# A change to a kernel

A Trainium2 kernel in Tile. Each change is traced through the code before it is run; then its result is given, and at the end why.

## The inputs

From the reference program:

~~~python
D_MODEL = 1024
BATCH = 1
SEQ = 1024
DEPTH = 2
CHUNK = 64
N_META = 16
N_PAD = CHUNK - N_META
N_MIXERS = 2
RMS_EPS = 1e-6
L2_EPS = 1e-6
GDN_QK_HEADS = 8
GDN_V_HEADS = 16
GDN_HEAD_DIM = 128
GDN_CONV = 4
GDN_KEY_DIM = GDN_QK_HEADS * GDN_HEAD_DIM
GDN_VAL_DIM = GDN_V_HEADS * GDN_HEAD_DIM
GDN_QKV_DIM = 2 * GDN_KEY_DIM + GDN_VAL_DIM
GDN_IN = GDN_QKV_DIM + GDN_VAL_DIM + 2 * GDN_V_HEADS
ML_HEADS = 4
ML_QK_DIM = 128
ML_V_DIM = 256
ML_GATE_CAP = 15.0
ML_QK_TOT = ML_HEADS * ML_QK_DIM
ML_V_TOT = ML_HEADS * ML_V_DIM
ML_IN = 2 * ML_QK_TOT + 2 * ML_V_TOT + 2 * ML_HEADS
FFN_DIM = 2816
FFN_CONV = 3
N_GDN_LAYERS = (DEPTH + 1) // 2
N_ML_LAYERS = DEPTH // 2
kernel_name = "hybrid_gdn_mlstm_convffn_trunk"
_drawn_inputs = setup_inputs
def setup_inputs(seed: int = 0) -> dict:
    key = jax.random.key(seed)
    ks = jax.random.split(key, 20)
    f32 = jnp.float32
    nrm = lambda k, shape, s: jax.random.normal(k, shape, f32) * s
    x = nrm(ks[0], (BATCH, SEQ, D_MODEL), 1.0)
    meta_tokens = nrm(ks[1], (N_META, D_MODEL), 1.0)
    norm_w = 1.0 + nrm(ks[2], (DEPTH, 4, D_MODEL), 0.05)
    gdn_w_in = nrm(ks[3], (N_GDN_LAYERS, D_MODEL, GDN_IN), D_MODEL ** -0.5)
    gdn_conv_w = nrm(ks[4], (N_GDN_LAYERS, GDN_CONV, GDN_QKV_DIM), GDN_CONV ** -0.5)
    gdn_a_log = jnp.log(jax.random.uniform(ks[5], (N_GDN_LAYERS, GDN_V_HEADS), f32, 1.0, 16.0))
    dt = jnp.exp(jax.random.uniform(ks[6], (N_GDN_LAYERS, GDN_V_HEADS), f32, np.log(1e-3), np.log(1e-1)))
    gdn_dt_bias = dt + jnp.log(-jnp.expm1(-dt))
    gdn_norm_w = 1.0 + nrm(ks[7], (N_GDN_LAYERS, GDN_HEAD_DIM), 0.05)
    gdn_w_out = nrm(ks[8], (N_GDN_LAYERS, GDN_VAL_DIM, D_MODEL), GDN_VAL_DIM ** -0.5)
    ml_w_in = nrm(ks[9], (N_ML_LAYERS, D_MODEL, ML_IN), D_MODEL ** -0.5)
    ig_b = nrm(ks[10], (N_ML_LAYERS, ML_HEADS), 0.1)
    fg_b = jnp.linspace(3.0, 6.0, ML_HEADS, dtype=f32)[None] + nrm(ks[11], (N_ML_LAYERS, ML_HEADS), 0.1)
    ml_gate_b = jnp.concatenate([ig_b, fg_b], -1)
    ml_norm_w = 1.0 + nrm(ks[12], (N_ML_LAYERS, ML_V_TOT), 0.05)
    ml_w_out = nrm(ks[13], (N_ML_LAYERS, ML_V_TOT, D_MODEL), ML_V_TOT ** -0.5)
    ffn_w_up = nrm(ks[14], (DEPTH, D_MODEL, 2 * FFN_DIM), D_MODEL ** -0.5)
    ffn_conv_w = nrm(ks[15], (DEPTH, FFN_CONV, 2 * FFN_DIM), FFN_CONV ** -0.5)
    ffn_conv_b = nrm(ks[16], (DEPTH, 2 * FFN_DIM), 0.01)
    ffn_w_down = nrm(ks[17], (DEPTH, FFN_DIM, D_MODEL), FFN_DIM ** -0.5)
    return {"x": x, "meta_tokens": meta_tokens, "norm_w": norm_w,
            "gdn_w_in": gdn_w_in, "gdn_conv_w": gdn_conv_w, "gdn_a_log": gdn_a_log,
            "gdn_dt_bias": gdn_dt_bias, "gdn_norm_w": gdn_norm_w, "gdn_w_out": gdn_w_out,
            "ml_w_in": ml_w_in, "ml_gate_b": ml_gate_b, "ml_norm_w": ml_norm_w, "ml_w_out": ml_w_out,
            "ffn_w_up": ffn_w_up, "ffn_conv_w": ffn_conv_w, "ffn_conv_b": ffn_conv_b, "ffn_w_down": ffn_w_down}
def setup_inputs(seed=0):
    import zlib
    import numpy as np
    out = dict(_drawn_inputs(seed))
    spreads = {}
    factors = {'ffn_conv_b': 4.202}
    for name, (base, spread) in spreads.items():
        noise = np.random.default_rng([zlib.crc32(name.encode()), seed]).standard_normal(out[name].shape)
        drawn = base * np.exp(spread * noise) if base else spread * noise
        out[name] = __import__('jax').numpy.asarray(drawn.astype(out[name].dtype))
    for name, factor in factors.items():
        out[name] = (out[name] * factor).astype(out[name].dtype)
    return out
~~~

## The kernel

This version passes the check below. Parts that the changes do not touch are left out, as marked.

~~~python
from itertools import islice
import numpy as np
import concourse.bass as bass
import concourse.tile as tile
from concourse import mybir
from concourse.masks import make_identity
F32 = mybir.dt.float32
F32R = mybir.dt.float32r
F16 = mybir.dt.float16
AF = mybir.ActivationFunctionType
ALU = mybir.AluOpType
PSUM = bass.MemoryType.PSUM
DRAM = bass.MemoryType.DRAM
P = 128
D = 1024
KD = D // P
SEQ = 1024
NMETA = 16
NTOK = NMETA + SEQ
BS = 348
NB = 3
TP = NB * BS
CH = 116
NC_B = BS // CH
NCH = TP // CH
NQK = 8
NV = 16
GDN_COLS = 6176
GDN_T = 48
ML_H = 4
ML_T = 24
FFN = 2816
NF = FFN // P
EPS = 1e-6
LEVELS = (2, 4, 8, 16, 32, 64)
def weave(*parts):
    live = [[g, max(n, 1), 0] for g, n in parts]
    while live:
        p = min(live, key=lambda p: (p[2] + 0.5) / p[1])
        try:
            next(p[0])
            p[2] += 1
        except StopIteration:
            live.remove(p)
def run(g):
    for _ in g:
        pass
class Trunk:
    def __init__(self, tc, a):
        self.tc, self.nc, self.a = tc, tc.nc, a
    def page(self, tag, name, bufs, dt=F32):
        return self.pool.tile([P, BS], dt, tag=tag, name=name, bufs=bufs)
    def split_weights(self, src, name, km=None, cols=P):
        nc = self.nc
        n = km[0] * km[1] if km else KD
        hi = self.pw.tile([P, KD, P], F32R, tag="whi", name=f"whi_{name}")[:, :, :cols]
        lo = self.pw.tile([P, KD, P], F32R, tag="wlo", name=f"wlo_{name}")[:, :, :cols]
        half = n // 2
        for i in range(2):
            sl = slice(i * half, (i + 1) * half)
            raw = self.pw.tile([P, KD // 2, P], F32, tag="raw", name=f"raw_{name}_{i}", bufs=2)[:, :half, :cols]
            if km:
                kh = km[0] // 2
                nc.sync.dma_start(raw.rearrange("p (k m) c -> p k m c", k=kh), src[:, i * kh : (i + 1) * kh])
            else:
                nc.sync.dma_start(raw, src[:, sl])
            nc.scalar.copy(hi[:, sl], raw)
            nc.gpsimd.tensor_tensor(lo[:, sl], raw, hi[:, sl].bitcast(F32), ALU.subtract)
        return hi, lo
    def split_act(self, src, hi, lo, lo_engine=None):
        nc = self.nc
        nc.scalar.copy(hi, src)
        (lo_engine or nc.vector).tensor_tensor(lo, src, hi.bitcast(F32), ALU.subtract)
    def mm3(self, out, w, x, k0, start, stop):
        nc = self.nc
        nc.tensor.matmul(out, w[0], x[0], start=start, stop=False)
        nc.tensor.matmul(out, w[0], x[1], start=False, stop=False)
        nc.tensor.matmul(out, w[1], x[0], start=False, stop=stop)
    def project(self, w, b, name, rows=P):
        ps = self.ps.tile([P, 512], F32, tag="pj", name=f"pj_{name}_{b}", bufs=2)
        for k in range(KD):
            self.mm3(ps[:rows, :BS], (w[0][:, k, :], w[1][:, k, :]), self.x[b][k], k, k == 0, k == KD - 1)
        return ps[:rows, :BS]
    def rstd(self, ps, scale, eps, name, tag="rs", bufs=2):
        nc = self.nc
        t = self.page(tag, f"rs_{name}", bufs)
        nc.scalar.activation(t, ps, AF.Ln, bias=self.const(eps), scale=scale)
        nc.scalar.activation(t, t, AF.Exp, scale=-0.5)
        return t
    def const(self, v):
        return self.consts[v]
    def scratch(self, name):
        return self.page("ast", name, 3)
    def feature_sum(self, pages, name):
        nc = self.nc
        ps = self.ps.tile([P, 512], F32, tag="sp", name=f"fs_{name}", bufs=2)
        for m in range(0, len(pages), 2):
            sq = [self.scratch(f"sq_{name}_{m + i}") for i in range(2)]
            for i in range(2):
                nc.scalar.activation(sq[i], pages[m + i], AF.Square)
            nc.gpsimd.tensor_tensor(sq[0], sq[0], sq[1], ALU.add)
            nc.tensor.matmul(ps[:, :BS], self.ones, sq[0], start=m == 0, stop=m + 2 == len(pages))
        return ps[:, :BS]
    def pre_norm(self, hs, b, row, name):
        nc = self.nc
        out = []
        for m in range(KD):
            hi = self.page("A", f"xh_{name}_{b}_{m}", 48, F32R)
            lo = self.page("A", f"xl_{name}_{b}_{m}", 48, F32R)
            w = self.nw[:, row, m : m + 1]
            nc.scalar.activation(hi, hs[m], AF.Copy, scale=w)
            nc.vector.scalar_tensor_tensor(lo, hs[m], w, hi.bitcast(F32), ALU.mult, ALU.subtract)
            out.append((hi, lo))
        return out, self.rstd(self.feature_sum(hs, f"{name}{b}"), 1.0 / D, EPS, f"{name}{b}", "rx", 3)
    def boundary(self, mix, b, post, pre, name):
        nc = self.nc
        hs = []
        for m in range(KD):
            h = self.fp.tile([P, BS], F32, tag="hs", name=f"hs_{name}_{b}_{m}", bufs=KD)
            nc.sync.dma_start(h, self.hs_src[b][m])
            hs.append(h)
        r = self.rstd(self.feature_sum(mix, f"o{name}{b}"), 1.0 / D, EPS, f"o{name}{b}")
        last = pre is None
        new_src = []
        for m in range(KD):
            nc.vector.scalar_tensor_tensor(mix[m], mix[m], self.nw[:, post, m : m + 1], r, ALU.mult, ALU.mult)
            (nc.vector if m % 2 else nc.gpsimd).tensor_tensor(hs[m], hs[m], mix[m], ALU.add)
            if last:
                t0 = max(NMETA - b * BS, 0)
                t1 = min(NTOK - b * BS, BS)
                o0 = b * BS + t0 - NMETA
                nc.sync.dma_start(self.a["out"][m * P : (m + 1) * P, o0 : o0 + t1 - t0], hs[m][:, t0:t1])
            else:
                d = self.pd.tile([P, BS], F32, tag=f"hs_{name}_{b}_{m}", name=f"hsd_{name}_{b}_{m}", bufs=1)
                nc.sync.dma_start(d, hs[m])
                new_src.append(d)
        if last:
            return None
        self.new_src.append(new_src)
        return self.pre_norm(hs, b, pre, name)
    def out_group(self, g, ks, last, w, inputs, acc, name, post, pre, tag):
        nc = self.nc
        n = len(ks)
        def slab(mp):
            t = self.split_weights(
                w[ks[0] : ks[0] + n, :, 2 * mp : 2 * mp + 2, :].rearrange("k p m c -> p k m c"), f"{name}{g}_{mp}", (n, 2)
            )
            return t
        def unit(b, m, t):
            ps = self.ps.tile([P, 512], F32, tag="pj", name=f"op_{name}_{g}_{b}_{m}", bufs=2)
            for i, k in enumerate(ks):
                self.mm3(ps[:, :BS], (t[0][:, 2 * i + m % 2, :], t[1][:, 2 * i + m % 2, :]), inputs(k, b), i, i == 0, i == n - 1)
            if g == 0:
                acc[b][m] = self.page(tag, f"acc_{name}_{b}_{m}", self.bufs[tag])
                nc.vector.tensor_copy(acc[b][m], ps[:, :BS])
            else:
                with self.tc.high_priority(3000 if last else 0):
                    nc.vector.tensor_tensor(acc[b][m], acc[b][m], ps[:, :BS], ALU.add)
        slabs = [slab(mp) for mp in range(KD // 2)]
        if last:
            self.new_src, nxt = [], []
            ins = nc.scalar.preload_act_table_set("natural_log_exp_and_others")
            self.order(ins, self.last_act)
        for b in range(NB):
            for m in range(KD):
                unit(b, m, slabs[m // 2])
                yield
            if last:
                nxt.append(self.boundary(acc[b], b, post, pre, name))
        if last:
            self.hs_src = self.new_src
            self.x, self.r = zip(*nxt) if pre is not None else (None, None)
    def gate_rows(self, w, b, name):
        row = self.core.tile([P, BS], F32, tag="e", name=f"grow_{name}_{b}", bufs=3)[:32]
        self.nc.vector.tensor_tensor(row, self.project(w, b, f"g{name}", rows=32), self.r[b][:32], ALU.mult)
        return row
    def gates_columns(self, rows, name):
        nc = self.nc
        cols = self.core.tile([CH, BS], F32, tag="att", name=f"gcol_{name}", bufs=4)[:, : NCH * 32]
        pt = self.ps.tile([P, 512], F32, tag="sp", name=f"gt_{name}", bufs=2)
        for c in range(NCH):
            row = rows[c // NC_B][:, c % NC_B * CH : (c % NC_B + 1) * CH]
            nc.tensor.transpose(pt[:CH, c * 32 : (c + 1) * 32], row, self.ident[:32, :32])
        nc.vector.tensor_copy(cols, pt[:CH, : NCH * 32])
        return cols.rearrange("p (c g) -> p c g", g=32)
    def pair(self, n, name, tag="att"):
        t = self.core.tile([CH, BS], F32, tag=tag, name=name, bufs=4)
        return t[:, :n], t[:, n : 2 * n]
    def log1p_exp_neg_abs(self, x, u, z, z2, p):
        nc = self.nc
        nc.scalar.activation(u, x, AF.Abs)
        nc.scalar.activation(u, u, AF.Exp, scale=-1.0)
        nc.vector.tensor_scalar(z, u, 2.0, None, ALU.add)
        nc.vector.reciprocal(z, z)
# ... lines 195 to 202 left out
    def decay_tables(self, g, li, n, name):
        nc = self.nc
        w = n * NCH
        mk = lambda s, p=CH: self.tp.tile([p, n, NCH], F32, tag=f"dt_{s}", name=f"dt_{s}_{name}", bufs=1)
        f = lambda t: t.rearrange("p h c -> p (h c)")
        pg = self.ps.tile([P, 512], F32, tag="sp", name=f"cum_{name}", bufs=2)
        nc.tensor.matmul(pg[:CH, :w], self.tri, g, start=True, stop=True)
        G, s1, nE, kt, gt = mk("G"), mk("s1"), mk("nE"), mk("kt"), mk("gt", P)
        nc.vector.tensor_copy(f(G), pg[:CH, :w])
        pl = self.ps.tile([P, 512], F32, tag="sp", name=f"tot_{name}", bufs=2)
        nc.tensor.matmul(pl[:, :w], self.ones[:CH, :], g, start=True, stop=True)
        nc.scalar.activation(f(gt), pl[:, :w], AF.Exp)
        nc.vector.tensor_tensor(f(s1), li, f(G), ALU.subtract)
        nc.vector.tensor_tensor(f(kt), pl[:CH, :w], f(s1), ALU.add)
        nc.scalar.activation(f(kt), f(kt), AF.Exp)
# ... lines 218 to 220 left out
    def decay_block(self, tb, li, h, b, name, rows_bias=None):
        nc = self.nc
        pr = self.ps.tile([P, 512], F32, tag="sp", name=f"row_{name}", bufs=2)
# ... lines 224 to 226 left out
        eG = self.core.tile([P, BS], F32, tag="e", name=f"eG_{name}", bufs=3)
        nc.scalar.activation(eG, pr[:, :BS], AF.Exp)
        E = self.core.tile([CH, BS], F32, tag="e", name=f"E_{name}", bufs=3)
# ... lines 230 to 235 left out
    def score_block(self, lhs, rhs, mask, name):
        nc = self.nc
        ps = self.ps.tile([P, 512], F32, tag="sp", name=f"sc_{name}", bufs=2)
        for c in range(NC_B):
            sl = slice(c * CH, (c + 1) * CH)
            nc.tensor.matmul(ps[:CH, sl], lhs[:, sl], rhs[:, sl], start=True, stop=True)
        out = self.core.tile([CH, BS], F32, tag=f"sc_{name[:2]}", name=f"scs_{name}", bufs=1)
        v = lambda t: t.rearrange("p (c i) -> p c i", c=NC_B)
        nc.vector.tensor_tensor(v(out), v(ps[:CH, :BS]), mask.unsqueeze(1).broadcast_to([CH, NC_B, CH]), ALU.mult)
        return out
    def gdn_gates(self, rows):
        nc = self.nc
        cols = self.gates_columns(rows, "gdn")
        w = NV * NCH
        hc = lambda t: t.rearrange("p (h c) -> p h c", c=NCH)
        swap = lambda lo: cols[:, :, lo : lo + NV].rearrange("p c h -> p h c")
        bx, ax = self.pair(w, "gd_x")
        u, z = self.pair(w, "gd_u")
        z2, p = self.pair(w, "gd_p")
        g, _ = self.pair(w, "gd_g", "qd")
        lb = self.tp.tile([CH, NV, NCH], F32, tag="lb", name="gd_lb", bufs=1)
# ... lines 257 to 259 left out
        lbf = lb.rearrange("p h c -> p (h c)")
        nc.vector.scalar_tensor_tensor(lbf, bx, 0.0, p, ALU.min, ALU.subtract)
        self.log1p_exp_neg_abs(ax, u, z, z2, p)
        nc.vector.scalar_tensor_tensor(g, ax, 0.0, p, ALU.max, ALU.add)
        nc.vector.tensor_tensor(hc(g), hc(g), self.nea.unsqueeze(2).broadcast_to([CH, NV, NCH]), ALU.mult)
        return lb, self.decay_tables(g, lbf, NV, "gdn")
    def gdn(self):
# ... lines 267 to 271 left out
        tiles = lambda h: [h, NQK + h, 2 * NQK + 2 * h, 2 * NQK + 2 * h + 1, 32 + 2 * h, 32 + 2 * h + 1]
        def project(n):
            h, part = divmod(n, NB)
            if part < 2:
                if h + 1 < NQK:
                    t = tiles(h + 1)
                    yield from self.gdn_project(h + 1, t[2 * part : 2 * part + 2], 2 * part)
                    if part == 1:
                        self.burst([y for i in range(4) for y in self.pages_of[h + 1, i]], self.last, AF.Silu)
            elif h + 1 < NQK:
                yield from self.gdn_project(h + 1, tiles(h + 1)[4:], 4)
                self.burst([y for i in (4, 5) for y in self.pages_of[h + 1, i]], self.last, AF.Silu)
        wg = self.split_weights(a["gdn_gate_w"], "gdn_gates", None, 32)
        t0 = tiles(0)
        ws = [self.split_weights(a["gdn_w_in"][t], f"gi{t}") for t in t0[:3]]
        rows = []
        for b in range(NB):
            rows.append(self.gate_rows(wg, b, "gdn"))
            for i in range(3):
                self.gdn_unit(0, i, t0[i], ws[i], b)
        lb, tb = self.gdn_gates(rows)
        run(self.gdn_project(0, t0[3:4], 3))
        self.burst([y for i in range(4) for y in self.pages_of[0, i]], self.last, AF.Silu)
        def first():
            yield from self.gdn_project(0, tiles(0)[4:], 4)
            self.burst([y for i in (4, 5) for y in self.pages_of[0, i]], self.last, AF.Silu)
        weave((self.gdn_prepare(0, tb, lb), 13), (first(), 6))
        out = self.gdn_out([0, 1, 2])
        for n in range(n_all):
            parts = [(self.gdn_recur(n, tb), 15)]
            if n + 1 < n_all:
                parts.insert(0, (self.gdn_prepare(n + 1, tb, lb), 13))
            if n:
                parts.append((self.gdn_finish(n - 1), 2))
            parts.append((project(n), 6) if n < n_all - NB else (islice(out, 16), 16))
            weave(*parts)
        weave((self.gdn_finish(n_all - 1), 2), (out, 24))
    def conv(self, pool, ps, y, taps, bias, key, b, name, bufs):
        nc = self.nc
        K = taps.shape[1]
        u = pool.tile([P, K - 1 + BS], F32, tag="u", name=f"u_{name}", bufs=bufs)
        nc.vector.tensor_tensor(u[:, K - 1 :], ps, self.r[b], ALU.mult)
        old = self.tails.pop(key, None)
        if old is None:
            nc.gpsimd.memset(u[:, : K - 1], 0.0)
        else:
            nc.gpsimd.tensor_copy(u[:, : K - 1], old)
        if b < NB - 1:
            tail = pool.tile([P, K - 1], F32, tag="tail", name=f"tail_{name}", bufs=6)
            nc.gpsimd.tensor_copy(tail, u[:, BS:])
            self.tails[key] = tail
        nc.scalar.activation(y, u[:, K - 1 :], AF.Identity, scale=taps[:, K - 1 : K], bias=0.0 if bias is None else bias)
        for j in range(K - 2, -1, -1):
            ins = nc.vector.scalar_tensor_tensor(y, u[:, j : j + BS], taps[:, j : j + 1], y, ALU.mult, ALU.add)
        return ins
    def gdn_unit(self, h, i, t, w, b):
        nc = self.nc
        ps = self.project(w, b, f"gi{t}")
        y = self.page("C", f"gy_{t}_{b}", self.c_pages)
        self.pages_of.setdefault((h, i), []).append(y)
        if i >= 4:
            self.last = nc.vector.tensor_tensor(y, ps, self.r[b], ALU.mult)
        else:
            self.last = self.conv(self.core, ps, y, self.cw[:, t, :], None, t, b, f"g{t}_{b}", 2)
    def gdn_project(self, h, tiles, i0):
        for i, t in enumerate(tiles):
            w = self.split_weights(self.a["gdn_w_in"][t], f"gi{t}")
            for b in range(NB):
                self.gdn_unit(h, i0 + i, t, w, b)
                yield
    def burst(self, pages, after, func):
        tc, nc = self.tc, self.nc
        with tc.high_priority(100000):
            prev = after
            for y in pages:
                ins = nc.scalar.activation(y, y, func)
                self.order(ins, prev)
                prev = ins
            self.last_act = nc.scalar.preload_act_table_set("natural_log_exp_and_others")
            self.order(self.last_act, prev)
    def order(self, later, earlier):
        self.tc.add_manual_dep(
            later.ins,
            earlier.ins.name,
            mybir.DependencyInfo(mybir.DependencyClass.NoSync, mybir.DependencyReason.DATA),
            reason="issue order",
        )
    def gdn_prepare(self, n, tb, lb):
# ... lines 360 to 362 left out
        nm = f"{h}_{b}"
        ksq = self.scratch(f"ksq_{nm}")
        nc.scalar.activation(ksq, k, AF.Square)
        ps = self.ps.tile([P, 512], F32, tag="sp", name=f"kn_{nm}", bufs=2)
        nc.tensor.matmul(ps[:, :BS], self.ones, ksq, start=True, stop=True)
        rk = self.rstd(ps[:, :BS], 1.0, EPS, f"k{nm}")
        nc.vector.tensor_tensor(k, k, rk, ALU.mult)
        yield
# ... lines 371 to 374 left out
        at, qd, invs = [], [], []
        XT = [None, None]
        for i in range(2):
            vh = 2 * h + i
            E, eG = self.decay_block(tb, lb, vh, b, f"{vh}_{b}")
            invs.append(self.inverse(kk, E, f"{vh}_{b}", i, XT))
            next(invs[i])
            att = core.tile([CH, BS], F32, tag="att", name=f"att_{vh}_{b}", bufs=4)
            nc.gpsimd.tensor_tensor(att, qk, E, ALU.mult)
            at.append(att)
            qe = core.tile([P, BS], F32, tag="qd", name=f"qd_{vh}_{b}", bufs=4)
            nc.gpsimd.tensor_tensor(qe, q, eG, ALU.mult)
            qd.append(qe)
            yield
        while invs:
# ... lines 390 to 394 left out
    def gdn_recur(self, n, tb):
# ... lines 396 to 398 left out
        at, qd, XT = self.blocks[n]
# ... lines 400 to 403 left out
        def turn(c):
            cc = b * NC_B + c
            sl = slice(c * CH, (c + 1) * CH)
            kts[c] = core.tile([CH, 2, P], F32, tag="ktb", name=f"ktb_{nm}_{c}", bufs=2)
            vts[c] = core.tile([CH, 2, P], F32, tag="vt", name=f"vt_{nm}_{c}", bufs=2)
            pt = self.ps.tile([P, 512], F32, tag="sp", name=f"tr_{nm}_{c}", bufs=2)
            for i, t in enumerate((k, v0, v1)):
                nc.tensor.transpose(pt[:CH, i * P : (i + 1) * P], t[:, sl], self.ident)
            nc.scalar.copy(vts[c], pt[:CH, P : 3 * P].rearrange("p (i d) -> p i d", i=2))
            nc.vector.tensor_tensor(
                kts[c],
                pt[:CH, :P].unsqueeze(1).broadcast_to([CH, 2, P]),
                tb["kt"][:, 2 * h : 2 * h + 2, cc : cc + 1].broadcast_to([CH, 2, P]),
                ALU.mult,
            )
        o = core.tile([P, 2, BS], F32, tag="o", name=f"o_{nm}", bufs=2)
        def outputs(c, S, wv):
            sl = slice(c * CH, (c + 1) * CH)
            po = self.ps.tile([P, 512], F32, tag="sp", name=f"oc_{nm}_{c}", bufs=2)
            for i in range(2):
                os = po[:, i * CH : (i + 1) * CH]
                if S is not None:
                    nc.tensor.matmul(os, S[:, i, :], qd[i][:, sl], start=True, stop=False)
                nc.tensor.matmul(os, wv[:, i, :], at[i][:, sl], start=S is None, stop=True)
            nc.scalar.copy(o[:, :, sl], po[:, : 2 * CH].rearrange("p (i t) -> p i t", i=2))
        waiting = None
        turn(0); turn(1)
        yield
        for c in range(NC_B):
            S = self.S
            cc = b * NC_B + c
            sl = slice(c * CH, (c + 1) * CH)
            cn = f"{nm}_{c}"
            if S is None:
                r = [vts[c][:, i, :] for i in range(2)]
            else:
                ps = self.ps.tile([P, 512], F32, tag="sp", name=f"ks_{cn}", bufs=2)
                nc.tensor.matmul(ps[:CH, : 2 * P], k[:, sl], S.rearrange("p i d -> p (i d)"), start=True, stop=True)
                r = []
                for i in range(2):
                    rt = core.tile([CH, P], F32, tag=f"r{i}", name=f"r{i}_{cn}", bufs=1)
                    nc.vector.scalar_tensor_tensor(
                        rt, ps[:CH, i * P : (i + 1) * P], tb["nE"][:, 2 * h + i, cc : cc + 1], vts[c][:, i, :], ALU.mult, ALU.add
                    )
                    r.append(rt)
                yield
            pw = self.ps.tile([P, 512], F32, tag="sp", name=f"w_{cn}", bufs=2)
            for i in range(2):
                nc.tensor.matmul(pw[:CH, i * P : (i + 1) * P], XT[i][:, sl], r[i], start=True, stop=True)
            wv = core.tile([CH, 2, P], F32, tag="wv", name=f"wv_{cn}", bufs=2)
            nc.vector.tensor_copy(wv.rearrange("p i d -> p (i d)"), pw[:CH, : 2 * P])
            if c + 2 < NC_B:
                turn(c + 2)
            yield
            if cc < NCH - 1:
                pn = self.ps.tile([P, 512], F32, tag="sp", name=f"S_{cn}", bufs=2)
                for i in range(2):
                    nc.tensor.matmul(pn[:, i * P : (i + 1) * P], kts[c][:, i, :], wv[:, i, :], start=True, stop=True)
                Sn = core.tile([P, 2, P], F32, tag="S", name=f"St_{cn}", bufs=2)
                if S is None:
                    nc.vector.tensor_copy(Sn.rearrange("p i d -> p (i d)"), pn[:, : 2 * P])
                else:
                    for i in range(2):
                        nc.vector.scalar_tensor_tensor(
                            Sn[:, i, :], S[:, i, :], tb["gt"][:, 2 * h + i, cc : cc + 1], pn[:, i * P : (i + 1) * P], ALU.mult, ALU.add
# ... lines 469 to 477 left out
        qsq = core.tile([P, BS], F32, tag="qsq", name=f"qsq_{nm}", bufs=1)
        nc.scalar.activation(qsq, q, AF.Square, scale=float(np.sqrt(P * EPS * P)))
        self.blocks[n] = (o, qsq)
    def gdn_finish(self, n):
        h, b = divmod(n, NB)
        o, qsq = self.blocks.pop(n)
        for i in range(2):
            vh = 2 * h + i
            z = self.pages_of[h, 4 + i][b]
            self.finish_head([o[:, i, :]], [z], [self.gnw], qsq, vh, b, 1.28e-10, f"{vh}_{b}")
            yield
    def finish_head(self, os, zs, ws, extra, k0, b, eps, name):
# ... lines 490 to 492 left out
        for i, o in enumerate(os):
            sq = self.scratch(f"osq_{name}_{i}")
            nc.scalar.activation(sq, o, AF.Square)
            if acc is not None:
                nc.gpsimd.tensor_tensor(sq, sq, acc, ALU.add)
            acc = sq
        ps = self.ps.tile([P, 512], F32, tag="sp", name=f"on_{name}", bufs=2)
        nc.tensor.matmul(ps[:, :BS], self.ones, acc, start=True, stop=True)
        r = self.rstd(ps[:, :BS], 1.0 / (n * P), eps, f"on{name}")
        for i, o in enumerate(os):
            nc.vector.scalar_tensor_tensor(o, o, ws[i], r, ALU.mult, ALU.mult)
            y = self.scratch(f"gy_{name}_{i}")
            nc.gpsimd.tensor_tensor(y, o, zs[i], ALU.mult)
            d = self.pd.tile([P, BS], F32, tag=f"o_{self.sub}_{k0 + i}_{b}", name=f"od_{self.sub}_{k0 + i}_{b}", bufs=1)
            nc.sync.dma_start(d, y)
            self.o_src[k0 + i, b] = d
    def inverse(self, kk, E, name, par, out):
# ... lines 510 to 512 left out
        half = lambda tag, n, dt=F16: core.tile([CH, NC_B, CH], dt, tag=tag, name=f"{tag}_{name}", bufs=n)
# ... lines 514 to 516 left out
        A = core.tile([CH, BS], F32, tag="e", name=f"A_{name}", bufs=3)
        nc.gpsimd.tensor_tensor(A, kk, E, ALU.mult)
        nc.gpsimd.tensor_tensor(al, v3(A), ah, ALU.subtract)
        yield
        I, Ib = self.i16, self.i16.unsqueeze(1).broadcast_to([CH, NC_B, CH])
        X, Z = half("X", 2), half("Z", 2)
        bank = lambda tag, n: self.ps.tile([P, 512], F32, tag=tag, name=f"{tag}_{name}_{n}", bufs=2)[:CH]
# ... lines 524 to 573 left out
        R = half("l0", 2)
# ... lines 575 to 580 left out
        XT = core.tile([CH, BS], F32, tag="XT", name=f"XT_{name}", bufs=4)
        nc.scalar.copy(XT, pf[:, :BS])
        out[par] = XT
    def ml_gates(self, rows):
        nc = self.nc
        cols = self.gates_columns(rows, "ml")
        w = ML_H * NCH
        hc = lambda t: t.rearrange("p (h c) -> p h c", c=NCH)
        li = self.tp.tile([CH, ML_H, NCH], F32, tag="li", name="mg_li", bufs=1)
# ... lines 590 to 592 left out
        p, _ = self.pair(w, "mg_p")
        for t, lo in ((lif, 0), (lf, ML_H)):
            src = cols[:, :, lo : lo + ML_H].rearrange("p c h -> p h c")
            nc.vector.tensor_tensor(hc(t), src, self.mgb[:, lo : lo + ML_H].unsqueeze(2).broadcast_to([CH, ML_H, NCH]), ALU.add)
            nc.scalar.activation(t, t, AF.Tanh, scale=1.0 / 15.0)
            nc.vector.tensor_scalar(t, t, 15.0, None, ALU.mult)
        self.log1p_exp_neg_abs(lf, u, z, z2, p)
        nc.vector.scalar_tensor_tensor(lf, lf, 0.0, p, ALU.min, ALU.subtract)
        return li, self.decay_tables(lf, lif, ML_H, "ml")
    def mlstm(self):
# ... lines 603 to 606 left out
        tiles = lambda h: [h, ML_H + h, 8 + 2 * h, 9 + 2 * h, 16 + 2 * h, 17 + 2 * h]
        def project(n):
            h, part = divmod(n, NB)
            if h + 1 < ML_H:
                yield from self.ml_project(h + 1, tiles(h + 1)[2 * part : 2 * part + 2], 2 * part)
                if part == 2:
                    self.burst([y for i in (4, 5) for y in self.pages_of[h + 1, i]], self.last, AF.Sigmoid)
        def first():
            yield from self.ml_project(0, t0[4:], 4)
            self.burst([y for i in (4, 5) for y in self.pages_of[0, i]], self.last, AF.Sigmoid)
        wg = self.split_weights(a["ml_gate_w"], "ml_gates", None, 32)
        t0 = tiles(0)
        ws = [self.split_weights(a["ml_w_in"][t], f"mi{t}") for t in t0[:3]]
        rows = []
        for b in range(NB):
            rows.append(self.gate_rows(wg, b, "ml"))
            for i in range(3):
                self.ml_unit(0, i, t0[i], ws[i], b)
        li, tb = self.ml_gates(rows)
        run(self.ml_project(0, t0[3:4], 3))
        n_all = ML_H * NB
        weave((self.ml_prepare(0, tb, li), 4), (first(), 6))
        out = self.ml_out([0])
        for n in range(n_all):
            parts = [(self.ml_recur(n, tb), 9), (project(n), 6) if n < n_all - NB else (islice(out, 8), 8)]
            if n + 1 < n_all:
                parts.insert(0, (self.ml_prepare(n + 1, tb, li), 4))
            if n:
                parts.append((self.ml_finish(n - 1), 1))
            weave(*parts)
        weave((self.ml_finish(n_all - 1), 1), (out, 1))
    def ml_unit(self, h, i, t, w, b):
        nc = self.nc
        ps = self.project(w, b, f"mi{t}")
        y = self.page("C", f"my_{t}_{b}", self.c_pages)
        self.pages_of.setdefault((h, i), []).append(y)
        if i == 0:
            self.last = nc.vector.scalar_tensor_tensor(y, ps, float(P) ** -0.5, self.r[b], ALU.mult, ALU.mult)
        else:
            self.last = nc.vector.tensor_tensor(y, ps, self.r[b], ALU.mult)
    def ml_project(self, h, tiles, i0):
        for i, t in enumerate(tiles):
            w = self.split_weights(self.a["ml_w_in"][t], f"mi{t}")
            for b in range(NB):
                self.ml_unit(h, i0 + i, t, w, b)
                yield
    def ml_prepare(self, n, tb, li):
        nc, core = self.nc, self.core
        h, b = divmod(n, NB)
        q, k = self.pages_of[h, 0][b], self.pages_of[h, 1][b]
        nm = f"{h}_{b}"
        qk = self.score_block(k, q, self.m_incl, f"mq{nm}")
        yield
        E, eG = self.decay_block(tb, li, h, b, f"m{nm}")
        at = core.tile([CH, BS], F32, tag="att", name=f"matt_{nm}", bufs=4)
        nc.gpsimd.tensor_tensor(at, qk, E, ALU.mult)
        qd = core.tile([P, BS], F32, tag="qd", name=f"mqd_{nm}", bufs=4)
        nc.gpsimd.tensor_tensor(qd, q, eG, ALU.mult)
        yield
        self.blocks[n] = (at, qd)
    def ml_recur(self, n, tb):
# ... lines 668 to 670 left out
        at, qd = self.blocks[n]
# ... lines 672 to 674 left out
        ktb = core.tile([CH, NC_B, P], F32, tag="ktb", name=f"mktb_{nm}", bufs=2)
        vt = core.tile([CH, NC_B, 3, P], F32, tag="vt", name=f"mvt_{nm}", bufs=2)
        nc.gpsimd.memset(vt[:, :, 2, :], 1.0)
        for c in range(NC_B):
            cc = b * NC_B + c
            sl = slice(c * CH, (c + 1) * CH)
            pt = self.ps.tile([P, 512], F32, tag="px", name=f"mtr_{nm}_{c}", bufs=2)
            for i, t in enumerate((k, v0, v1)):
                nc.tensor.transpose(pt[:CH, i * P : (i + 1) * P], t[:, sl], self.ident)
            nc.scalar.copy(vt[:, c, :2, :], pt[:CH, P : 3 * P].rearrange("p (i d) -> p i d", i=2))
            nc.vector.tensor_scalar(ktb[:, c, :], pt[:CH, :P], tb["kt"][:, h, cc : cc + 1], None, ALU.mult)
            yield
        o = core.tile([P, 3, BS], F32, tag="o", name=f"mo_{nm}", bufs=2)
        fl = lambda t: t.rearrange("p i d -> p (i d)")
        for c in range(NC_B):
            S = self.S
# ... lines 691 to 693 left out
            po = self.ps.tile([P, 512], F32, tag="pp", name=f"moc_{cn}", bufs=2)
            for i in range(3):
                os = po[:, i * CH : (i + 1) * CH]
                if S is not None:
                    nc.tensor.matmul(os, S[:, i, :], qd[:, sl], start=True, stop=False)
                nc.tensor.matmul(os, vt[:, c, i, :], at[:, sl], start=S is None, stop=True)
            nc.scalar.copy(o[:, :, sl], po[:, : 3 * CH].rearrange("p (i t) -> p i t", i=3))
            yield
            if cc < NCH - 1:
                pn = self.ps.tile([P, 512], F32, tag="pp", name=f"mS_{cn}", bufs=2)
                nc.tensor.matmul(pn[:, : 3 * P], ktb[:, c, :], fl(vt[:, c, :, :]), start=True, stop=True)
                Sn = core.tile([P, 3, P], F32, tag="S", name=f"mSt_{cn}", bufs=2)
                if S is None:
                    nc.vector.tensor_copy(fl(Sn), pn[:, : 3 * P])
                else:
                    nc.vector.scalar_tensor_tensor(fl(Sn), fl(S), tb["gt"][:, h, cc : cc + 1], pn[:, : 3 * P], ALU.mult, ALU.add)
                self.S = Sn
# ... lines 711 to 726 left out
    def gdn_out(self, groups):
        return self.mixer_out(groups, NV, self.a["gdn_w_out"], "go", 1, 2)
    def ml_out(self, groups):
        return self.mixer_out(groups, 2 * ML_H, self.a["ml_w_out"], "mo", 5, 6)
    def mixer_out(self, groups, nk, w_out, name, post, pre):
        nc = self.nc
        if groups[0] == 0:
# ... lines 734 to 746 left out
    def ffn(self, L, post, pre):
# ... lines 748 to 750 left out
        def unit(j, half, w, b):
            t = half * NF + j
            ps = self.project(w, b, f"fu{L}_{t}")
            y = self.fp.tile([P, BS], F32, tag="fy", name=f"fy_{L}_{t}_{b}", bufs=5)
# ... lines 755 to 764 left out
        weights = lambda j, half: self.split_weights(a["ffn_w_up"][L, half * NF + j], f"fu{L}_{half * NF + j}")
# ... lines 766 to 781 left out
        for g, ks in enumerate(groups):
            make(ks)
            run(self.out_group(g, ks, g == len(groups) - 1, a["ffn_w_down"][L], lambda k, b: mids[k, b], acc, f"f{L}", post, pre, "C"))
    def ffn_constants(self, L):
        self.fcw = self.fp.tile([P, 2 * NF, 3], F32, name=f"fcw_{L}")
        self.fcb = self.fp.tile([P, 2 * NF], F32, name=f"fcb_{L}")
        self.nc.sync.dma_start(self.fcw, self.a["ffn_conv_w"][:, L])
        self.nc.sync.dma_start(self.fcb, self.a["ffn_conv_b"][:, L])
    def page_m(self, name, dt=F32):
        return self.fp.tile([P, BS], dt, tag="M", name=name, bufs=25)
    def run(self, ctx):
        tc, nc, a = self.tc, self.nc, self.a
        self.c_pages = 24
        self.bufs = dict(A=48, C=self.c_pages)
        self.pool = ctx.enter_context(tc.tile_pool(name="pages", bufs=1))
        self.pw = ctx.enter_context(tc.tile_pool(name="weights", bufs=4))
        self.pc = ctx.enter_context(tc.tile_pool(name="constants", bufs=1))
        self.pd = ctx.enter_context(tc.tile_pool(name="spill", bufs=1, space=DRAM))
        self.ps = ctx.enter_context(tc.tile_pool(name="psum", bufs=1, space=PSUM))
        pc = self.pc
        ld = lambda n, shape, dt=F32: self._load(n, shape, dt)
        self.ident = pc.tile([P, P], F32, name="ident")
        make_identity(nc, self.ident)
        self.ones = pc.tile([P, P], F32, name="ones")
        nc.vector.memset(self.ones, 1.0)
        self.i16 = pc.tile([CH, CH], F16, name="i16")
        nc.vector.tensor_copy(self.i16, self.ident[:CH, :CH])
        self.tri = ld("tri", [CH, CH])
        self.m_incl = ld("tri", [CH, CH], name="m_incl") if False else self.tri
        self.m_strict = ld("m_strict", [CH, CH])
        self.m0 = ld("m0", [CH, CH], F16)
        mw = a["mlev"].shape[1]
        ml = ld("mlev", [CH, mw], F16)
        self.mlev, o = [], 0
        for s in LEVELS:
            n = {2: 58, 4: 56, 8: 56, 16: 64, 32: 64, 64: 64}[s]
            self.mlev.append(ml[:, o : o + n])
            o += n
        self.nw = ld("norm_w", [P, 8, KD])
# ... lines 821 to 828 left out
        self.consts = {}
        vals = (EPS, 1.28e-10)
        ct = pc.tile([P, len(vals)], F32, name="cvals")
        for i, v in enumerate(vals):
            nc.vector.memset(ct[:, i : i + 1], v)
            self.consts[v] = ct[:, i : i + 1]
        self.hs_src = [[a["hs0"][b, m] for m in range(KD)] for b in range(NB)]
        def phase(name, bufs=1):
            return tc.tile_pool(name=name, bufs=bufs, reuse_waits="tile")
        first = []
        self.tails = {}
        for b in range(NB):
            hs = []
            for m in range(KD):
                h = self.page("C", f"hs_in_{b}_{m}", self.c_pages)
                nc.sync.dma_start(h, self.hs_src[b][m])
                hs.append(h)
            first.append(self.pre_norm(hs, b, 0, "in"))
        self.x, self.r = zip(*first)
        with phase("gdn_tables") as self.tp, phase("gdn_core") as self.core:
            self.plev = []
            for s in LEVELS:
                t = self.core.tile([CH, NC_B, CH], F16, tag=f"pl{s}", name=f"pl{s}", bufs=1)
                nc.gpsimd.memset(t, 0.0)
                self.plev.append(t)
            self.sub = "g"
            self.gdn()
        with phase("ffn0") as self.fp:
            self.ffn_constants(0)
            run(self.gdn_out([3]))
# ... lines 859 to 866 left out
    def _load(self, n, shape, dt=F32, name=None):
        t = self.pc.tile(shape, dt, name=name or f"c_{n}")
        self.nc.sync.dma_start(t, self.a[n])
        return t
def constants():
# ... lines 872 to 879 left out
    for s in LEVELS:
        rows = np.arange(CH)[:, None]
        n = {2: 58, 4: 56, 8: 56, 16: 64, 32: 64, 64: 64}[s]
        cols = np.arange(CH + 64)
        cols = cols[(cols // s) % 2 == 0][:n][None, :]
        parts.append(((rows // (2 * s) == cols // (2 * s)) & ((rows // s) % 2 == 1)).astype(np.float16))
    c["mlev"] = np.concatenate(parts, 1)
    return c
def arrange(x, meta_tokens, norm_w, gdn_w_in, gdn_conv_w, gdn_a_log, gdn_dt_bias, gdn_norm_w, gdn_w_out, ml_w_in, ml_gate_b, ml_norm_w, ml_w_out, ffn_w_up, ffn_conv_w, ffn_conv_b, ffn_w_down):
    f = lambda t: np.ascontiguousarray(t)
    hs = np.concatenate([meta_tokens, x[0], np.zeros((TP - NTOK, D), x.dtype)], 0)
    o = {}
    o["hs0"] = f(hs.reshape(NB, BS, KD, P).transpose(0, 2, 3, 1))
    cols = lambda w, n: f(w[:, : n * P].reshape(KD, P, n, P).transpose(2, 1, 0, 3))
    rows = lambda w: f(w.reshape(-1, P, KD, P))
    pad32 = lambda w: f(np.concatenate([w, np.zeros((D, 32 - w.shape[1]), w.dtype)], 1).reshape(KD, P, 32).transpose(1, 0, 2))
    o["gdn_w_in"] = cols(gdn_w_in[0], GDN_T)
    o["gdn_gate_w"] = pad32(gdn_w_in[0][:, GDN_T * P :])
    o["gdn_w_out"] = rows(gdn_w_out[0])
    o["ml_w_in"] = cols(ml_w_in[0], ML_T)
    o["ml_gate_w"] = pad32(ml_w_in[0][:, ML_T * P :])
    o["ml_w_out"] = rows(ml_w_out[0])
    o["ffn_w_up"] = np.stack([cols(ffn_w_up[l], 2 * NF) for l in range(2)])
    o["ffn_w_down"] = np.stack([rows(ffn_w_down[l]) for l in range(2)])
    o["norm_w"] = f(norm_w.reshape(8, KD, P).transpose(2, 0, 1))
    o["gdn_conv_w"] = f(gdn_conv_w[0].reshape(4, 32, P).transpose(2, 1, 0))
# ... lines 906 to 914 left out
def build(nc, arrays):
    from contextlib import ExitStack
    a = {}
    for n, v in arrays.items():
        a[n] = nc.dram_tensor(f"in_{n}_dram", v.shape, mybir.dt.from_np(v.dtype), kind="ExternalInput").ap()
    a["out"] = nc.dram_tensor("out_0_dram", (D, SEQ), F32, kind="ExternalOutput").ap()
    with tile.TileContext(nc) as tc, ExitStack() as ctx:
        Trunk(tc, a).run(ctx)
def kernel(**inputs):
    import concourse.bacc as bacc
    from concourse.bass_utils import run_bass_kernel_spmd
    nc = bacc.Bacc("TRN2", target_bir_lowering=False, num_devices=1)
    arrays = arrange(**{n: np.asarray(v) for n, v in inputs.items()})
    build(nc, arrays)
    r = run_bass_kernel_spmd(nc, [{f"in_{n}_dram": v for n, v in arrays.items()}], core_ids=[0])
    out = r.results[0]["out_0_dram"]
    return np.ascontiguousarray(out.T)[None]
~~~

## The check

Each version is built for the chip and then run in the instruction-level simulator with its race detector on. The run must end, and the outputs must be finite and agree with the reference within bounds. A version can fail by a data race, a semaphore race, a deadlock, NaN or inf, wrong values, a read of memory that it has not written, or a refusal by the build. The simulator fills memory that was never written with NaN and refuses most reads of bytes that still belong to an earlier tile. Tile gives a tile its slot at its first write; tiles of one tag take their slots in the order in which the code first writes them, while other ready work may be reordered; a deadlock over slots is found when the kernel is built. The race detector takes semaphore waits and drains, with what follows from them, as order. Queue order serves between TensorE's matmuls and transposes, except in the row-tile case below; on another engine it does not order a compute instruction's write after an earlier compute instruction's read, whatever the distance. It also counts as data races, when nothing orders them, two engines on one PSUM bank and 32-partition quadrant, reads included; two matmuls from different row tiles of one tiling mode into one bank and quadrant; and two Pool instructions in which different Q7 cores both read or both write the same 16 partitions, the cores being counted from each operand's start partition. A wait on an engine's compute instruction covers its earlier compute instructions. Most reads of SBUF or PSUM bytes last written under another tensor's name are refused, padding included.

## Change 1, to the kernel above

~~~diff
--- before.py
+++ after.py
@@ -101,17 +101,30 @@
             nc.gpsimd.tensor_tensor(sq[0], sq[0], sq[1], ALU.add)
             nc.tensor.matmul(ps[:, :BS], self.ones, sq[0], start=m == 0, stop=m + 2 == len(pages))
         return ps[:, :BS]
-    def pre_norm(self, hs, b, row, name):
-        nc = self.nc
+    def pre_norm(self, hs, b, row, name, late):
+        nc = self.nc
+        r = None if late else self.rstd(self.feature_sum(hs, f"{name}{b}"), 1.0 / D, EPS, f"{name}{b}")
         out = []
         for m in range(KD):
             hi = self.page("A", f"xh_{name}_{b}_{m}", 48, F32R)
             lo = self.page("A", f"xl_{name}_{b}_{m}", 48, F32R)
             w = self.nw[:, row, m : m + 1]
-            nc.scalar.activation(hi, hs[m], AF.Copy, scale=w)
-            nc.vector.scalar_tensor_tensor(lo, hs[m], w, hi.bitcast(F32), ALU.mult, ALU.subtract)
+            if late:
+                nc.scalar.activation(hi, hs[m], AF.Copy, scale=w)
+                nc.vector.scalar_tensor_tensor(lo, hs[m], w, hi.bitcast(F32), ALU.mult, ALU.subtract)
+            else:
+                y = self.scratch(f"xs_{name}_{b}_{m}")
+                nc.vector.scalar_tensor_tensor(y, hs[m], w, r, ALU.mult, ALU.mult)
+                self.split_act(y, hi, lo, nc.gpsimd if m % 3 == 2 else nc.vector)
             out.append((hi, lo))
+        if not late:
+            return out, None
         return out, self.rstd(self.feature_sum(hs, f"{name}{b}"), 1.0 / D, EPS, f"{name}{b}", "rx", 3)
+    def take(self, out, ps, b, copy=None):
+        r = self.r[b]
+        if r is None:
+            return (copy or self.nc.vector.tensor_copy)(out, ps)
+        return self.nc.vector.tensor_tensor(out, ps, r[: out.shape[0]], ALU.mult)
     def boundary(self, mix, b, post, pre, name):
         nc = self.nc
         hs = []
@@ -137,7 +150,7 @@
         if last:
             return None
         self.new_src.append(new_src)
-        return self.pre_norm(hs, b, pre, name)
+        return self.pre_norm(hs, b, pre, name, True)
     def out_group(self, g, ks, last, w, inputs, acc, name, post, pre, tag):
         nc = self.nc
         n = len(ks)
@@ -172,7 +185,7 @@
             self.x, self.r = zip(*nxt) if pre is not None else (None, None)
     def gate_rows(self, w, b, name):
         row = self.core.tile([P, BS], F32, tag="e", name=f"grow_{name}_{b}", bufs=3)[:32]
-        self.nc.vector.tensor_tensor(row, self.project(w, b, f"g{name}", rows=32), self.r[b][:32], ALU.mult)
+        self.take(row, self.project(w, b, f"g{name}", rows=32), b)
         return row
     def gates_columns(self, rows, name):
         nc = self.nc
@@ -310,7 +323,7 @@
         nc = self.nc
         K = taps.shape[1]
         u = pool.tile([P, K - 1 + BS], F32, tag="u", name=f"u_{name}", bufs=bufs)
-        nc.vector.tensor_tensor(u[:, K - 1 :], ps, self.r[b], ALU.mult)
+        self.take(u[:, K - 1 :], ps, b, nc.scalar.copy)
         old = self.tails.pop(key, None)
         if old is None:
             nc.gpsimd.memset(u[:, : K - 1], 0.0)
@@ -320,7 +333,7 @@
             tail = pool.tile([P, K - 1], F32, tag="tail", name=f"tail_{name}", bufs=6)
             nc.gpsimd.tensor_copy(tail, u[:, BS:])
             self.tails[key] = tail
-        nc.scalar.activation(y, u[:, K - 1 :], AF.Identity, scale=taps[:, K - 1 : K], bias=0.0 if bias is None else bias)
+        nc.scalar.activation(y, ps if self.r[b] is None else u[:, K - 1 :], AF.Identity, scale=taps[:, K - 1 : K], bias=0.0 if bias is None else bias)
         for j in range(K - 2, -1, -1):
             ins = nc.vector.scalar_tensor_tensor(y, u[:, j : j + BS], taps[:, j : j + 1], y, ALU.mult, ALU.add)
         return ins
@@ -330,7 +343,7 @@
         y = self.page("C", f"gy_{t}_{b}", self.c_pages)
         self.pages_of.setdefault((h, i), []).append(y)
         if i >= 4:
-            self.last = nc.vector.tensor_tensor(y, ps, self.r[b], ALU.mult)
+            self.last = self.take(y, ps, b)
         else:
             self.last = self.conv(self.core, ps, y, self.cw[:, t, :], None, t, b, f"g{t}_{b}", 2)
     def gdn_project(self, h, tiles, i0):
@@ -427,7 +440,7 @@
                 nc.tensor.matmul(os, wv[:, i, :], at[i][:, sl], start=S is None, stop=True)
             nc.scalar.copy(o[:, :, sl], po[:, : 2 * CH].rearrange("p (i t) -> p i t", i=2))
         waiting = None
-        turn(0); turn(1)
+        turn(0)
         yield
         for c in range(NC_B):
             S = self.S
@@ -452,8 +465,8 @@
                 nc.tensor.matmul(pw[:CH, i * P : (i + 1) * P], XT[i][:, sl], r[i], start=True, stop=True)
             wv = core.tile([CH, 2, P], F32, tag="wv", name=f"wv_{cn}", bufs=2)
             nc.vector.tensor_copy(wv.rearrange("p i d -> p (i d)"), pw[:CH, : 2 * P])
-            if c + 2 < NC_B:
-                turn(c + 2)
+            if c + 1 < NC_B:
+                turn(c + 1)
             yield
             if cc < NCH - 1:
                 pn = self.ps.tile([P, 512], F32, tag="sp", name=f"S_{cn}", bufs=2)
@@ -643,7 +656,7 @@
         if i == 0:
             self.last = nc.vector.scalar_tensor_tensor(y, ps, float(P) ** -0.5, self.r[b], ALU.mult, ALU.mult)
         else:
-            self.last = nc.vector.tensor_tensor(y, ps, self.r[b], ALU.mult)
+            self.last = self.take(y, ps, b)
     def ml_project(self, h, tiles, i0):
         for i, t in enumerate(tiles):
             w = self.split_weights(self.a["ml_w_in"][t], f"mi{t}")
@@ -843,7 +856,7 @@
                 h = self.page("C", f"hs_in_{b}_{m}", self.c_pages)
                 nc.sync.dma_start(h, self.hs_src[b][m])
                 hs.append(h)
-            first.append(self.pre_norm(hs, b, 0, "in"))
+            first.append(self.pre_norm(hs, b, 0, "in", False))
         self.x, self.r = zip(*first)
         with phase("gdn_tables") as self.tp, phase("gdn_core") as self.core:
             self.plev = []
~~~

### Trace

1. Hunks in order.
 - `pre_norm` gains `late`. False computes `r` first (tag "rs", 2 bufs), writes `y` in scratch (tag "ast", 3 bufs), splits it into `hi`/`lo` (tag "A", 48) and returns `None` for `r`. True keeps the old path ("rx", 3 bufs).
 - New `take(out, ps, b, copy)`: a plain copy if `self.r[b]` is None, otherwise a multiply by `r[: out.shape[0]]`.
 - `boundary` passes True.
 - `gate_rows` uses `take` on 32 rows.
 - `conv` fills `u` by `take` with `nc.scalar.copy`, and the first tap reads `ps` when `r` is None.
 - `gdn_unit` (i >= 4) and `ml_unit` (i != 0) use `take`.
 - `gdn_recur`: `turn(0)` alone up front, then `turn(c + 1)` inside the loop. Touches "ktb", "vt" (2 bufs each) and "sp" (2 PSUM banks).
 - `run` passes False for the first norm.

2. `pre_norm` with late False, block b=0. `hs` is 8 pages of "C", loaded by DMA. `feature_sum` takes pairs of scratch tiles: m=0 uses slots 0,1; m=2 uses slot 2 and then slot 0. Each pair is freed by the Pool add and the matmul, neither of which needs a later scratch tile. `rstd` needs `self.const(EPS)`: is it there yet? `self.consts[v] = ct[:, i : i + 1]` with a memset stands above the loop in `run`, so yes.

3. The scaling loop. For m=0, `scalar_tensor_tensor(y, hs[m], w, r, ALU.mult, ALU.mult)` takes hs[m] and r as `[128,348]` SBUF tensors and w as a `[128,1]` scalar, all starting at partition 0. `y` takes one "ast" slot. Its readers are the scalar copy into `hi` and the subtract into `lo`. m=3 reuses a slot after m=0's two readers; m=7 waits likewise on m=4. Could this cycle? The readers write "A" pages: 2 x 8 x 3 = 48 equals the tag's 48 bufs, so no "A" wait arises in this phase. No cycle.

4. `split_act(y, hi, lo, nc.gpsimd if m % 3 == 2 else nc.vector)`: m=2 and m=5 go to Pool. Every operand there is SBUF, so the PSUM ban on Pool is not met. Subtraction of a bitcast `hi` into an F32R tile on Pool is the form that `split_weights` also uses. Pool partitions start at 0 in all operands, so core k stays on its own 16 partitions in neighbouring Pool instructions. Tile orders the scalar write of `hi` before the subtract, since the accesses are traced.

5. Lifetime of `r`: "rs" has 2 bufs and `r` is read by eight vector instructions. Block b=2's `rstd` takes block 0's slot after those eight. They depend on nothing from block 2. "rx" is now first written at the first boundary; its three uses there match 3 bufs. "C": 24 pages for `hs_in`, freed by the Square and the vector read; the GDN pages then follow, with no dependence back.

6. Values. Old: (W (h w)) r, with r per token. r is per column and equal on all partitions, because the `ones` matmul sums over every partition; scaling x before the projection gives the same product. Padding columns are zero: r is about 1/sqrt(1e-6) = 1000, y = 0, finite. hi/lo carry the fp32 y in the same two-part form as before, so accuracy does not fall materially.

7. Is any consumer in GDN still multiplying by `self.r[b]`, now None? Printed uses: `gate_rows`, `conv`, `gdn_unit`: all through `take`, or guarded by `self.r[b] is None`. `ml_unit` with i == 0 still reads `self.r[b]`, but the mLSTM runs after `out_group` sets `self.x, self.r = zip(*nxt)` from `boundary`, where late is True and r is a tile. Lines of `gdn` and of the ffn `unit` are left out; nothing is inferred from them.

8. `take` shapes. Gate: `row` is `[32,348]`, `ps[:32,:348]`; `tensor_copy` on vector, PSUM to SBUF fp32, legal. mLSTM gate: `r[:32]` against 32 rows. Conv in GDN: K=4, `u[:, 3:]` is 348 wide, equal to ps. FFN conv: K=3, `u[:, 2:]` with `r[:128]`. `gdn_unit`: the vector copy's returned instruction becomes `self.last`, again on the vector engine, so `burst` hangs its NoSync edge on the same kind of producer.

9. Conv with r None. ScalarE writes `u[:, 3:]` from PSUM, then ScalarE Identity reads the same PSUM tile into `y`. One engine reads the bank both times, so there is no collision between those two. The "pj" slot is freed after both; the next project on that bank waits for them. DVE then reads `u[:, j : j + 348]` for j = 2, 1, 0: columns 0..2 come from the memset or old tail on Pool, the rest from ScalarE. Tail copy `u[:, BS:]` covers columns 348..350, written by the scalar copy. All bytes have a writer before their first read. `y` is a write by ScalarE then updates by DVE, traced by Tile. Is ACT's table relevant? Per the Trainium skill's ScalarE page, copy and identity sit in every set, so the extra copy needs no switch.

10. `gdn_recur` by hand. Before the loop: `turn(0)`. c=0: `vts[0]`, `XT`; pw, wv; 1 < 3, so `turn(1)`; then pn reads `kts[0]`. c=1: `vts[1]` exists; `turn(2)` after wv; pn reads `kts[1]`. c=2: `vts[2]` exists; 3 < 3 is false. Each index is written exactly once before use.

11. Slots of "ktb"/"vt" with 2 bufs. Old code issued `turn(2)` before pn of c=0, so its slot waited on a reader later in the code. Now `turn(2)` in c=1 takes slot 0, whose last reader, pn of c=0, stands earlier. `vts[0]`'s readers (the rt instructions, or pw when S is None) are earlier too. Next block's `turn(0)` takes the slot of chunk 1 or of chunk 2, whose readers also stand earlier.

12. "sp" banks: does moving `turn(1)` after pw let a pt hold a bank while waiting for something that needs a bank behind it? pt frees once `vts` and `kts` are written; by step 11 those slots depend only on earlier sp tiles. In the last block cc = 8 skips pn, and kts[2] frees after its write. Yields are unchanged: one after the turns, the same ones in the loop, so `weave` counts hold. The left-out lines around `waiting` and `outputs` are not judged.

13. Space: no new tag, no changed size; "ast", "rs", "A" keep their bufs. PSUM tags are unchanged.

14. Weighing. No step ended in a fault. The riskiest new access is the GDN conv's second PSUM read in ScalarE, closed by both reads being on one engine and by `self.take(u[:, K - 1 :], ps, b, nc.scalar.copy)` writing every column from 3 on that the taps and tail read. The remaining doubt is a left-out use of `self.r` in GDN or a slot cycle through unseen lines. The forecast is a pass.

Verdict before the run: it passes the check (chance of passing: 88 in 100).

### Result

The version passed the check.

## Why change 1 passed

A near version deadlocked:

~~~text
DeadlockException: Deadlock detected!
Tile raw_gi32_0_1047 (needed by I-1048, InstDMACopy from kernel.py::66) is waiting for a slot of tag 'raw' of pool 'weights' (bufs=2); all of that tag's slots are held by raw_gi17_0_913, raw_gi17_1_917.
Tile whi_gi17_911 (needed by I-915, InstTensorCopy from kernel.py::67) is waiting for a slot of tag 'whi' of pool 'weights' (bufs=4); all of that tag's slots are held by whi_gdn_gates_399, whi_gi0_409, whi_gi16_429, whi_gi8_419.
Tile rs_in2_330 (needed by I-331, InstActivation from kernel.py::87) is waiting for a slot of tag 'rs' of pool 'pages' (bufs=2); all of that tag's slots are held by rs_in0_146, rs_in1_238.
[cut]
~~~

From that version to this one:

~~~diff
--- before.py
+++ after.py
@@ -118,11 +118,11 @@
                 self.split_act(y, hi, lo, nc.gpsimd if m % 3 == 2 else nc.vector)
             out.append((hi, lo))
-        if late:
-            r = self.rstd(self.feature_sum(hs, f"{name}{b}"), 1.0 / D, EPS, f"{name}{b}", "rx", 3)
-        return out, r
-    def take(self, out, ps, b):
+        if not late:
+            return out, None
+        return out, self.rstd(self.feature_sum(hs, f"{name}{b}"), 1.0 / D, EPS, f"{name}{b}", "rx", 3)
+    def take(self, out, ps, b, copy=None):
         r = self.r[b]
         if r is None:
-            return self.nc.scalar.copy(out, ps)
+            return (copy or self.nc.vector.tensor_copy)(out, ps)
         return self.nc.vector.tensor_tensor(out, ps, r[: out.shape[0]], ALU.mult)
     def boundary(self, mix, b, post, pre, name):
@@ -324,5 +324,5 @@
         K = taps.shape[1]
         u = pool.tile([P, K - 1 + BS], F32, tag="u", name=f"u_{name}", bufs=bufs)
-        self.take(u[:, K - 1 :], ps, b)
+        self.take(u[:, K - 1 :], ps, b, nc.scalar.copy)
         old = self.tails.pop(key, None)
         if old is None:
@@ -441,5 +441,5 @@
             nc.scalar.copy(o[:, :, sl], po[:, : 2 * CH].rearrange("p (i t) -> p i t", i=2))
         waiting = None
-        turn(0); turn(1)
+        turn(0)
         yield
         for c in range(NC_B):
@@ -466,6 +466,6 @@
             wv = core.tile([CH, 2, P], F32, tag="wv", name=f"wv_{cn}", bufs=2)
             nc.vector.tensor_copy(wv.rearrange("p i d -> p (i d)"), pw[:CH, : 2 * P])
-            if c + 2 < NC_B:
-                turn(c + 2)
+            if c + 1 < NC_B:
+                turn(c + 1)
             yield
             if cc < NCH - 1:
~~~

The easiest place to break was what `pre_norm` hands on as `r` when `late` is False. There `r` is an "rs" tile with two slots, already multiplied into `y`. The lines `if not late:` / `return out, None` keep it local: its last readers are the eight multiplies in the same call, so block 2's `rstd` can take block 0's slot.

The near version ended in `return out, r`, and its `if late:` replaced `r` only on the late path. So `self.r[b]` was the "rs" tile, and `take` read it in every GDN projection of that block. The message shows the result: `rs_in2_330` waits while `rs_in0_146` and `rs_in1_238` hold both slots. The likely ring: block 0's later readers, such as the unit of gi17, need `whi_gi17_911`. That waits on the weights gdn_gates, gi0, gi8 and gi16, whose block 2 projections need x from block 2, hence `rs_in2`.

The deciding rule comes from Tile's slot allocation and the message: a slot is freed only after all of its tile's accessors. Freed of the deadlock, that version would also have scaled x by `r` twice (not run). The message, which is cut, names no `ktb` or `vt` tile, so it does not show that the `turn` edit mattered.

On a chip. No chip run of this version is shown, and a pass in the simulator leaves that open.

The trace in hindsight. Step 5 decided it: `r` is read by eight vector instructions and block 2 takes block 0's slot after them. Step 7 supplied the other half, that the printed GDN consumers see None. The trace did not quote `return out, None` as the closing line, though step 1 records that None is returned.

Step 2's exact slot choice ("then slot 0") is a guess: the Pool add frees `sq[1]` before the matmul frees `sq[0]`; nothing rests on it.

The pass settles, for this build and simulator run, the doubts left open in steps 7, 12 and 14 over unseen uses of `self.r` and slot cycles through left-out lines.

To carry over. When a scale moves from a projection's output to its input, check that the scale tile from a tag with fewer slots than blocks is not also handed on, since later readers would hold its slots and apply it twice.
